# A change to a kernel

A Trainium2 kernel in raw Bass. Each change is traced through the code before it is run; then its result is given, and at the end why.

## The inputs

From the reference program:

~~~python
D_MODEL = 1024
BATCH = 1
SEQ = 2048
DEPTH = 1
CHUNK = 64
Q_BLOCK = 128
EPS = 1e-6
N_HEADS_A = 8
N_KV_A = 2
HEAD_DIM = 64
ROT_DIM = HEAD_DIM // 4
ROPE_THETA = 500000.0
N_IDX_HEADS = 8
IDX_DIM = 32
IDX_ROT_DIM = IDX_DIM // 4
TOPK_MAX = 256
WIDTH_A = N_HEADS_A * HEAD_DIM
POOL_WINDOWS = (2, 4, 8, 16)
N_POOL_GROUPS = 4
POOL_GROUP_DIM = 128
WIDTH_B = N_POOL_GROUPS * POOL_GROUP_DIM
N_BRANCHES = 2
SPLIT_SIZES = (
    WIDTH_A,
    N_KV_A * HEAD_DIM,
    N_KV_A * HEAD_DIM,
    N_IDX_HEADS * IDX_DIM,
    IDX_DIM,
    N_IDX_HEADS,
    WIDTH_A,
    WIDTH_B,
    WIDTH_B,
    N_BRANCHES * D_MODEL,
)
D_IN = int(sum(SPLIT_SIZES))
SPLIT_POINTS = [int(s) for s in np.cumsum(SPLIT_SIZES)[:-1]]
N_Q_HEADS = 8
N_KV_HEADS = 2
GQ = N_Q_HEADS // N_KV_HEADS
WINDOW = 128
BLOCK = 128
ROPE_THETA_2 = 10000.0
D_A = N_Q_HEADS * HEAD_DIM
D_KV = N_KV_HEADS * HEAD_DIM
CHUNK_2 = 128
N_GROUPS = 4
D_B = D_MODEL // 2
GROUP_W = D_B // N_GROUPS
NEG = -1e30
def setup_inputs(seed=0):
    out = dict(first_inputs(seed))
    for name, value in second_inputs(seed + 1).items():
        if name != "x":
            out[name + "_2"] = value
    return out
def setup_inputs(seed=0):
    import zlib
    import numpy as np
    out = dict(_drawn_inputs(seed))
    spreads = {}
    factors = {'norm_g': 5.422,
     'merge_bias': 8.0,
     'q_norm_g': 8.0,
     'k_norm_g': 8.0,
     'g_post_2': 33.744,
     'sinks_2': 200.0,
     'ln_v_g_2': 64.0,
     'ln_v_b_2': 200.0,
     'b_ada_2': 8.0,
     'g_pre_2': 8.0,
     'b_s_2': 33.89,
     'w_proj_a_2': 6.49}
    for name, (base, spread) in spreads.items():
        noise = np.random.default_rng([zlib.crc32(name.encode()), seed]).standard_normal(out[name].shape)
        drawn = base * np.exp(spread * noise) if base else spread * noise
        out[name] = __import__('jax').numpy.asarray(drawn.astype(out[name].dtype))
    for name, factor in factors.items():
        out[name] = (out[name] * factor).astype(out[name].dtype)
    return out
~~~

## The kernel

This version passes the check below. Parts that the changes do not touch are left out, as marked.

~~~python
from contextlib import ExitStack
import numpy as np
import concourse.bass as bass
from concourse import mybir
ALU = mybir.AluOpType
ACT = mybir.ActivationFunctionType
F32 = mybir.dt.float32
F32R = mybir.dt.float32r
BF16 = mybir.dt.bfloat16
F16 = mybir.dt.float16
I32 = mybir.dt.int32
U32 = mybir.dt.uint32
AX = mybir.AxisListType.X
DS = bass.ds
P = 128
SEQ = 2048
D = 1024
T = SEQ // P
KD = D // P
BANK = 512
GROUPS = SEQ // BANK
HD = 64
NH = 8
NKV = 2
REP = NH // NKV
# ... lines 26 to 31 left out
LOWEST = -3.0e38
# ... lines 33 to 35 left out
THIRD = 356
Q2, K2, V2, ZA2, UB2, VB2, ZB2, GA2 = 0, 512, 640, 768, 1280, 1792, 2304, 2816
WINDOWS = (2, 4, 8, 16)
HALO = 16
# ... lines 40 to 43 left out
    for theta, half in FREQS:
        out.append(np.float32(theta) ** (-np.arange(half, dtype=np.float32) / np.float32(half)))
    return [float(v) for v in np.concatenate(out)]
class Counter:
    def __init__(self, eng, sem, base=0):
        self.eng, self.sem, self.base, self.n = eng, sem, base, 0
    def __call__(self, ins):
        ins.then_inc(self.sem, 1)
        self.n += 1
        self.eng.wait_ge(self.sem, self.base + self.n)
# ... lines 54 to 76 left out
        with nc.allow_non_contiguous_dma(reason="a few KB of parameters"):
            sp.dma_start(c.gcol[:], c.norm_g.rearrange("o (k p) -> p (o k)", p=P)).then_inc(gcol_loaded, 16)
    def load_positions(sp):
        with nc.allow_non_contiguous_dma(reason="a few KB of parameters"):
# ... lines 81 to 83 left out
        with nc.allow_non_contiguous_dma(reason="a few KB of parameters"):
# ... lines 85 to 118 left out
        step = Counter(dve, dve_chain)
# ... lines 120 to 126 left out
        parts = [6.28125]
# ... lines 128 to 133 left out
        for part in parts:
# ... lines 135 to 138 left out
        step(nc.vector.scalar_tensor_tensor(out=mirrored[:], in0=ang[:], scalar=-1.0, in1=ang[:],
                                            op0=ALU.mult, op1=ALU.min))
# ... lines 141 to 159 left out
    def step(u):
        for offset, stage in stages:
            t = u - offset
            if 0 <= t < T:
                stage(t, t % 2, t // 2)
# ... lines 165 to 181 left out
def phase_tokens(c, stack, second):
    SCALE, H, PROJECT, HEADS, PACK, TURN = range(6)
    nc = c.nc
    sb, ps, sem = c.alloc(stack, "t2" if second else "t1")
# ... lines 186 to 191 left out
        width = 1280
        half = HD // 2
# ... lines 194 to 196 left out
        width = 3 * THIRD
        half = HD // 8
# ... lines 199 to 223 left out
        unread = sb("unread", [P, BANK], BF16)
# ... lines 225 to 240 left out
    w_loaded = [sem(f"w_loaded{k}") for k in range(KD)]
# ... lines 242 to 253 left out
    SEED = 2
# ... lines 255 to 662 left out
BATCHES = [((15, 11, 5), (13, 9, 7, 3)), ((14, 10, 4), (12, 8, 6, 2))]
NB = 7
NACT = 3
KEYS = 1024
def phase_first(c, stack):
    nc = c.nc
    sb, ps, sem = c.alloc(stack, "p1")
# ... lines 670 to 675 left out
    N_HALF = len(PLACES)
    N_UNITS = 2 * N_HALF
    SLOTS_W, NPR, NO = 3, 4, 4
# ... lines 679 to 681 left out
        half, at = divmod(n, N_HALF)
# ... lines 683 to 693 left out
    TILES = [list(a) + list(b) for a, b in BATCHES]
# ... lines 695 to 698 left out
    IDX_UNITS = [(0, 15), (52, 72)]
    TRY_UNITS = [(15, 52), (72, 106)]
# ... lines 701 to 707 left out
        lo, hi = IDX_UNITS[half]
        return max(0, (hi - lo) * KD * (x + 1 - FROM[half]) // (N_HEADS - FROM[half]))
    def beside_head(half, x, lag):
        lo, hi = IDX_UNITS[half]
        return [n for n in range(lo, hi) if slices(half, x - lag - 1) < (n - lo + 1) * KD <= slices(half, x - lag)]
    def beside_try(half, j):
        lo, hi = TRY_UNITS[half]
# ... lines 715 to 729 left out
    side = sb("side", [P, 2, SEQ], BF16)
# ... lines 731 to 748 left out
    w_loaded = [sem("w_even"), sem("w_odd")]
    w_hi_done, w_lo_done = sem("w_hi_done"), [sem(f"w_lo_done{n}") for n in range(SLOTS_W)]
    unit_done, evac_done, mul_done = sem("unit_done"), sem("evac_done"), sem("mul_done")
    stored = [sem(f"stored{n}") for n in range(NO)]
# ... lines 753 to 764 left out
    with nc.Block() as block:
# ... lines 766 to 848 left out
        def _(pool):
            nc.gpsimd.memset(edge[:], 0.0).then_inc(edge_zero, 1)
            pool.wait_ge(edge_zero, 1)
            nc.gpsimd.memset(edge[0:CHUNK, 2 * P - CHUNK:2 * P], NEG).then_inc(edge_ready, 1)
            for m in range(2 * CHUNKS):
                if not in_index(m):
                    pool.wait_ge(w_hi_done, m + 1)
                    for e in split_try(m):
                        if e % TRIES < TRIES - 1:
                            pool.wait_ge(cand_ready, e + 2)
                    for k in range(0, KD, 2):
                        last = nc.gpsimd.tensor_tensor(w_lo[:, m % SLOTS_W, k:k + 2], w_raw[:, m % 2, k:k + 2],
                                                       f32(w_hi[:, m % SLOTS_W, k:k + 2]), ALU.subtract)
                    last.then_inc(w_lo_done[m % SLOTS_W], 1)
# ... lines 863 to 930 left out
        def _(dve):
# ... lines 932 to 1002 left out
            def make_mask(half, b, step):
# ... lines 1004 to 1014 left out
                nc.vector.scalar_tensor_tensor(out=keep[:, 0:n], in0=ranks[:, 0:n], scalar=room[:, b:b + 1], in1=s,
                                               op0=ALU.is_le, op1=ALU.subtract).then_inc(tied, 1)
# ... lines 1017 to 1042 left out
        def _(pe):
            def products(n, k):
# ... lines 1045 to 1053 left out
                hi, lo = hT[:, 0, k, g * BANK:(g + 1) * BANK], hT[:, 1, k, g * BANK:(g + 1) * BANK]
# ... lines 1055 to 1083 left out
                for k in range(KD):
                    products(n, k)
def phase_attention(c, stack):
# ... lines 1087 to 1097 stand in the diff
    prob = sb("prob", [P, NPROB * REP, SEQ], F32)
    tops = sb("tops", [P, STATS, GROUPS], F32)
    top = sb("top", [P, STATS], F32)
    minus = sb("minus", [P, STATS], F32)
    total = sb("total", [P, STATS], F32)
    inv = sb("inv", [P, STATS], F32)
# ... lines 1104 to 1119 stand in the diff
        n = (i + 1) * P
        return [(k0, min(BANK, n - k0)) for k0 in range(0, n, BANK)]
    KEYS = [sum(i + 1 for i, _ in TURNS[:turn]) for turn in range(N_TURNS + 1)]
    PIECES = [sum(REP * len(pieces(i)) for i, _ in TURNS[:turn]) for turn in range(N_TURNS + 1)]
    TILES = [(turn, j) for turn, (i, _) in enumerate(TURNS) for j in range(i + 1)]
    N_TILES = len(TILES)
    AHEAD = 8
    LAG = 2
    PAIRED = 12
    def packed():
        out, b, col = [], 0, 0
        for i, _ in TURNS:
            n = (i + 1) * P
            if col + n > SEQ:
                b, col = b + 1, 0
            out.append((b, col))
            col += n
        return out
    BINS = packed()
# ... lines 1139 to 1141 left out
        return KEYS[max(t for t in range(N_TURNS) if BINS[t][0] == b) + 1] if b >= 0 else 0
    def place(turn, r):
        b, col = BINS[turn]
# ... lines 1145 to 1147 left out
    def feeding():
# ... lines 1149 to 1152 left out
        for turn, (i, _) in enumerate(TURNS):
# ... lines 1154 to 1156 left out
            for x, (r, m) in enumerate(items):
# ... lines 1158 to 1164 left out
                for q in range(REP) if turn < BATCHED else [r]:
                    exps_at[min(step + 1, KEYS[turn])].append((turn, q))
                inverts_at[min(step + 2, KEYS[turn])].append((turn, r))
        return scores_at, exps_at, inverts_at
    SCORES_AT, EXPS_AT, INVERTS_AT = feeding()
    SCORED_FROM = [min(n for n in range(N_TILES + 1) if any(TURNS[turn][0] == i for turn, _, _ in SCORES_AT[n])) for i in range(T)]
    def weighed_at(n):
        m = n - LAG
        size = 2 if m < PAIRED else 4
        return list(range(m - size + 1, m + 1)) if m >= 0 and m % size == size - 1 else []
    def ended_at(n):
        return [TILES[m][0] for m in weighed_at(n) if TILES[m][1] == TURNS[TILES[m][0]][0]]
    STEPS = N_TILES + LAG + 1
    with nc.Block() as block:
        @block.sync
        def _(sp):
            def load(i):
                s = i % NQ
                if i >= NQ:
                    sp.wait_ge(read, PIECES[2 * (i - NQ + 1)])
                sp.dma_start(f32(qT[:, s]).rearrange("p h t -> p (h t)"), c.qT[i]).then_inc(q_loaded[s], 16)
                sp.dma_start(mask[:, s, 0:(i + 1) * P], c.mask[i * P:(i + 1) * P, 0:(i + 1) * P]).then_inc(q_loaded[s], 16)
            def load_z(turn):
                i, g = TURNS[turn]
                if turn >= 2:
# ... lines 1190 to 1218 stand in the diff
        def _(pool):
            def normalise(turn, r):
                n = (TURNS[turn][0] + 1) * P
                pool.wait_ge(inv_done, negations(turn, r))
                if turn < BATCHED:
                    (at, col), st = place(turn, 0), (turn * REP) % STATS
                    p, f = prob[:, at:at + REP, col:col + n], spread(inv[:, st:st + REP], 2, n)
                else:
                    (at, col), st = place(turn, r), (turn * REP + r) % STATS
                    p, f = prob[:, at, col:col + n], inv[:, st:st + 1].to_broadcast([P, n])
                nc.gpsimd.tensor_tensor(p, p, f, ALU.mult).then_inc(normed, 1)
            for n in range(N_TILES + 1):
                for turn, r in INVERTS_AT[n]:
                    normalise(turn, r)
        @block.vector
        def _(dve):
            def scores(turn, r, m):
# ... lines 1236 to 1240 left out
                if g == 0 and r == 0 and m == 0:
                    dve.wait_ge(q_loaded[i % NQ], 32 * (i // NQ + 1))
# ... lines 1243 to 1245 left out
                nc.vector.tensor_tensor_reduce(out=prob[:, at, col + k0:col + k0 + n], in0=s_ps[unit % NS][:, 0:n],
                                               in1=mask[:, i % NQ, k0:k0 + n], scale=1.0, scalar=LOWEST, op0=ALU.add,
                                               op1=ALU.max, accum_out=tops[:, st, m:m + 1]).then_inc(read, 1)
# ... lines 1249 to 1257 left out
                nc.vector.tensor_reduce(top[:, st:st + 1], tops[:, st, 0:m + 1], AX, ALU.max).then_inc(maxed, 1)
# ... lines 1259 to 1261 left out
            def invert(turn, r):
                head = turn * REP + r
                st = head % STATS
# ... lines 1265 to 1268 left out
                lo = st - r if turn < BATCHED else st
                nc.vector.reciprocal(inv[:, lo:st + 1], total[:, lo:st + 1]).then_inc(inv_done, 1)
            def finish(turn):
                s = turn % 2
                dve.wait_ge(weighed, KEYS[turn + 1])
# ... lines 1274 to 1287 stand in the diff
        @block.scalar
        def _(act):
            def exponential(turn, r):
                n = (TURNS[turn][0] + 1) * P
                head = turn * REP + r
                st, (at, col) = head % STATS, place(turn, r)
                act.wait_ge(negated, negations(turn, r))
                if head >= STATS:
                    before, q = divmod(head - STATS, REP)
                    act.wait_ge(inv_done, negations(before, q))
                p = prob[:, at, col:col + n]
                nc.scalar.activation(p, p, ACT.Exp, bias=minus[:, st:st + 1], scale=SCALE, accum_out=total[:, st:st + 1]
                                     ).then_inc(exped, 1)
            def copy_keys(n):
                act.wait_ge(turned, n + 1)
# ... lines 1303 to 1308 stand in the diff
                copy_keys(n)
        @block.tensor
        def _(pe):
            def scores(turn, r, m):
# ... lines 1313 to 1315 left out
                if g == 0 and r == 0 and m == 0:
                    pe.wait_ge(q_loaded[i % NQ], 32 * (i // NQ + 1))
                    if i % 4 == 0:
                        pe.wait_ge(k_loaded, 16 * (i // 4 + 1))
                if unit >= NS:
                    pe.wait_ge(read, unit - NS + 1)
# ... lines 1322 to 1325 left out
            def turn_keys(n):
# ... lines 1327 to 1329 left out
                if n >= NT:
                    pe.wait_ge(copied, n - NT + 1)
                for r in range(REP):
                    at, col = place(turn, r)
                    last = nc.tensor.transpose(t_ps[n % NT][:, r, :], prob[:, at, col + j * P:col + (j + 1) * P], c.ident[:])
                last.then_inc(turned, 1)
            def weigh(n):
                turn, j = TILES[n]
                i, g = TURNS[turn]
                pe.wait_ge(copied, n + 1)
                if j == 0 and g == 0 and i % 4 == 0:
                    pe.wait_ge(v_loaded, 16 * (i // 4 + 1))
# ... lines 1342 to 1514 stand in the diff
    wa, wb, wo = (c.w_proj_a_2, c.w_proj_b_2, c.w_out_2) if second else (c.w_branch_a, c.w_branch_b, c.w_out)
    x_dram = c.x1 if second else c.x
    out_dram = c.out[0] if second else c.x1
    KB = KD // 2
# ... lines 1519 to 1521 left out
    NO = 4
# ... lines 1523 to 1528 left out
    src = sb("src", [P, 2, BANK], F32)
# ... lines 1530 to 1541 left out
    w_loaded, w_hi_done, w_lo_done = [sem(f"w_loaded{n}") for n in range(KD)], sem("w_hi_done"), sem("w_lo_done")
    raw_loaded = [sem(f"raw_loaded{x}") for x in range(RING)]
    src_loaded, g_loaded = [sem("s_even"), sem("s_odd")], [sem("g_even"), sem("g_odd")]
# ... lines 1545 to 1549 left out
    y_hi_done, y_lo_done, produced, out_done = sem("y_hi_done"), sem("y_lo_done"), sem("produced"), sem("out_done")
    x_loaded, stored = [sem("x_even"), sem("x_odd")], [sem("st_even"), sem("st_odd")]
    squared, meaned, powered, scaled = sem("squared"), sem("meaned"), sem("powered"), sem("scaled")
    ON_DVE = range(0, KD, 2)
    def part(w, k):
# ... lines 1555 to 1557 left out
    def wait_low(eng, x):
        if x in ON_DVE:
            eng.wait_ge(lo_done[0], ON_DVE.index(x) + 1)
# ... lines 1561 to 1564 left out
    def o_ps(t):
        return b_ps[t % NO][:].rearrange("p j n -> p (j n)")
    with nc.Block() as block:
        @block.sync
        def _(sp):
            def load_src(x):
                tg, k = divmod(x, KD)
                cols = slice(tg * BANK, (tg + 1) * BANK)
# ... lines 1573 to 1575 left out
                sp.dma_start(raw(x), branch[:, cols]).then_inc(raw_loaded[x] if x < RING else src_loaded[x % 2], 16)
            def load_weights(n):
                for half, w in enumerate((wa, wb)):
                    sp.dma_start(part(w_raw, n)[:, half * KB:(half + 1) * KB],
                                 w[0, :, n * P:(n + 1) * P].rearrange("(k p) n -> p k n", p=P)).then_inc(w_loaded[n], 16)
            def load_gates(u):
# ... lines 1582 to 1584 left out
                sp.dma_start(gates[:, u % 2], c.gT.rearrange("(b d) p t -> d p b t", b=2)[dc, :, :, tg * BANK:(tg + 1) * BANK]
                             ).then_inc(g_loaded[u % 2], 16)
# ... lines 1587 to 1622 left out
        def _(pool):
            def low(t):
                pool.wait_ge(y_hi_done, t + 1)
                nc.gpsimd.tensor_tensor(y_lo[:, t % 2], tile(t), f32(y_hi[:, t % 2]), ALU.subtract).then_inc(y_lo_done, 1)
            for x in range(GROUPS * KD):
                if x not in ON_DVE:
                    pool.wait_ge(hi_done, x + 1)
                    nc.gpsimd.tensor_tensor(in_lo[:, x % RING], raw(x), f32(in_hi[:, x % RING]), ALU.subtract
                                            ).then_inc(lo_done[1], 1)
            low(0)
            low(1)
            for k in range(1, KD - 1, 2):
                pool.wait_ge(wo_hi_done, k + 1)
                nc.gpsimd.tensor_tensor(part(w_lo, k), part(w_raw, k), f32(part(w_hi, k)), ALU.subtract
                                        ).then_inc(wo_lo_done[k], 1)
            for t in range(T):
                if t >= 1 and t + 1 < T:
                    low(t + 1)
                if second:
                    s = t % 2
                    pool.wait_ge(squared, t + 1)
                    nc.gpsimd.tensor_tensor(stat[:, s, 1:2], stat[:, s, 0:1], c.eps[:, 0:1], ALU.add).then_inc(meaned, 1)
                    pool.wait_ge(meaned, t + 1)
                    nc.gpsimd.tensor_tensor(stat[:, s, 2:3], stat[:, s, 1:2], c.minus_half[:, 0:1], ALU.pow).then_inc(powered, 1)
# ... lines 1647 to 1776 left out
def phase_second(c, stack):
    nc = c.nc
    sb, ps, sem = c.alloc(stack, "p2")
# ... lines 1780 to 1782 left out
    COLUMN = {"z": ZA2, "u": UB2, "b": ZB2, "g": GA2}
# ... lines 1784 to 1787 left out
    N_HALF = len(PLACES)
    N_UNITS = 2 * N_HALF
    SLOTS_W, NPR, NO = 3, 3, 4
    def unit_of(n):
        half, at = divmod(n, N_HALF)
# ... lines 1793 to 1803 left out
    PAIRS = REP // 2
    WIN = 2 * P
    TURNS = [(i, g) for i in range(T) for g in range(NKV)]
# ... lines 1807 to 1809 left out
    NT = 4
# ... lines 1811 to 1813 left out
        return sum(len(key_tiles(i)) for i, _ in TURNS[:turn])
    def turn_at(n, first):
        half, at = divmod(n, N_HALF)
# ... lines 1817 to 1837 left out
    pt = sb("pt", [P, NT, REP, P], F32)
    z = sb("z", [P, 2, PAIRS, P], F32)
    aT = sb("aT", [P, 2, PAIRS, P], F32)
# ... lines 1841 to 1843 left out
    o_ps = ps("o_ps", [P, PAIRS * P])
    h_loaded = [[sem(f"h_loaded{g}{k}") for k in range(KD)] for g in range(UNITS)]
    w_loaded = [sem("w_even"), sem("w_odd")]
# ... lines 1847 to 1849 left out
    stored = [sem(f"stored{n}") for n in range(NO)]
    sv_loaded = [sem("sv_even"), sem("sv_odd")]
    tile_loaded, z_loaded = [sem("tile_even"), sem("tile_odd")], [sem("zl_even"), sem("zl_odd")]
# ... lines 1853 to 1855 left out
    turned, copied, weighed, gated = sem("turned"), sem("copied"), sem("weighed"), sem("gated")
# ... lines 1857 to 1863 left out
    with nc.Block() as block:
# ... lines 1865 to 1889 left out
            def load_z(turn):
                i, g = TURNS[turn]
                for k in (2 * g, 2 * g + 1):
                    n = (i // 8) * N_HALF + PLACES.index((k, (i % 8) // 4))
                    slot, used = out_slot(n)
                    sp.wait_ge(stored[slot], 16 * (used + 1))
                if turn >= 2:
                    sp.wait_ge(gated, turn - 1)
                sp.dma_start(z[:, turn % 2], c.zuT[2 * g:2 * g + 2, :, i * P:(i + 1) * P].rearrange("c p t -> p c t")
                             ).then_inc(z_loaded[turn % 2], 16)
# ... lines 1900 to 1966 left out
        def _(pool):
            def split(m):
                pool.wait_ge(w_hi_done, m + 1)
                nc.gpsimd.tensor_tensor(w_lo[:, m % SLOTS_W], w_raw[:, m % 2], f32(w_hi[:, m % SLOTS_W]), ALU.subtract
                                        ).then_inc(w_lo_done, 1)
            def normalise(turn):
                s, lo = turn % 2, 0 if TURNS[turn][0] else P
                pool.wait_ge(inv_done, turn + 1)
                nc.gpsimd.tensor_tensor(prob[:, s, :, lo:], prob[:, s, :, lo:], spread(inv[:, s], 2, WIN - lo), ALU.mult
                                        ).then_inc(normed, 1)
            for n in range(N_UNITS):
                for m in split_at(n):
                    split(m)
                turn = turn_at(n, SCORES_AT)
                if turn is not None:
                    normalise(turn)
# ... lines 1983 to 2051 left out
            def finish(turn):
                s = turn % 2
                dve.wait_ge(weighed, keys_before(turn + 1))
                dve.wait_ge(z_loaded[s], 16 * (turn // 2 + 1))
                if turn >= 2:
                    dve.wait_ge(a_stored[s], 16 * (turn // 2))
                nc.vector.tensor_tensor(aT[:, s].rearrange("p c t -> p (c t)"), o_ps[:], z[:, s].rearrange("p c t -> p (c t)"),
                                        ALU.mult).then_inc(gated, 1)
# ... lines 2060 to 2084 left out
        def _(pe):
            def products(n):
# ... lines 2087 to 2092 left out
                for k in range(KD):
                    if place == 0:
                        pe.wait_ge(h_loaded[g][k], 16 * (half + 1))
                    hi, lo = hT[:, 0, k, g * BANK:(g + 1) * BANK], hT[:, 1, k, g * BANK:(g + 1) * BANK]
# ... lines 2097 to 2101 left out
            def scores(turn):
                i, g = TURNS[turn]
                s, lo = i % 2, 0 if i else P
# ... lines 2105 to 2113 left out
            def turn_keys(turn):
                i, g = TURNS[turn]
                pe.wait_ge(normed, turn + 1)
                for j, kt in enumerate(key_tiles(i)):
# ... lines 2118 to 2120 left out
                    for r in range(REP):
                        col = (kt - i + 1) * P
                        last = nc.tensor.transpose(t_ps[n % 2][:, r, :], prob[:, turn % 2, r, col:col + P], c.ident[:])
                    last.then_inc(turned, 1)
            def weigh(turn):
                i, g = TURNS[turn]
                tiles = key_tiles(i)
                if turn:
                    pe.wait_ge(gated, turn)
                for j, kt in enumerate(tiles):
                    n = keys_before(turn) + j
                    pe.wait_ge(copied, n + 1)
                    at = kt - i + 1
# ... lines 2134 to 2137 left out
            for n in range(N_UNITS):
# ... lines 2139 to 2142 left out
                if turn is not None:
                    weigh(turn)
                turn = turn_at(n, SCORES_AT)
# ... lines 2146 to 2152 stand in the diff
    (c.x, c.positions, c.norm_g, c.w_in, c.merge_bias, c.q_norm_g, c.k_norm_g, c.pool_w, c.pool_scale,
     c.w_branch_a, c.w_branch_b, c.w_out, c.c_2, c.positions_2, c.w_ada_2, c.b_ada_2, c.g_pre_2, c.g_post_2,
     c.w_in_2, c.sinks_2, c.ln_v_g_2, c.ln_v_b_2, c.w_s_2, c.b_s_2, c.w_proj_a_2, c.w_proj_b_2, c.w_out_2) = ins
    def alloc(stack, prefix):
        def sb(name, shape, dt):
            return stack.enter_context(nc.sbuf_tensor(f"{prefix}_{name}", shape, dt))
        def ps(name, shape):
            return stack.enter_context(nc.psum_tensor(f"{prefix}_{name}", shape, F32))
        def sem(name):
            return nc.alloc_semaphore(f"{prefix}_{name}")
        return sb, ps, sem
    c.alloc = alloc
# ... lines 2165 to 2176 left out
    c.zuT = dram("s_zuT", [12, P, SEQ])
    c.gT = dram("s_gT", [16, P, SEQ])
    c.aT = dram("s_aT", [4, P, SEQ])
    c.bT = dram("s_bT", [4, P, SEQ])
    c.x = c.x.rearrange("o s d -> (o s) d")
    with ExitStack() as keep:
        sb, _, _ = alloc(keep, "keep")
        c.ident = sb("ident", [P, P], F32)
# ... lines 2185 to 2190 left out
        c.pscale = sb("pscale", [P, 4], F32)
# ... lines 2192 to 2196 left out
        c.rcount = sb("rcount", [P, 4, HALO], F32)
        c.ada_a = sb("ada_a", [P, KD], F32)
        c.ada_b = sb("ada_b", [P, KD], F32)
        c.gpost_gate = sb("gpost_gate", [P, D], F32)
        c.wi = sb("wi", [P, T, IH], F32)
        steps = {
# ... lines 2203 to 2209 stand in the diff
            "out2": lambda c, st: phase_output(c, st, True),
        }
        for name in PHASES:
# ... lines 2213 to 2230 left out
~~~

## The check

Each version is built for the chip and then run in the instruction-level simulator with its race detector on. The run must end, and the outputs must be finite and agree with the reference within bounds. A version can fail by a data race, a semaphore race, a deadlock, NaN or inf, wrong values, a read of memory that it has not written, or a refusal by the build. The simulator fills memory that was never written with NaN and refuses most reads of bytes that still belong to an earlier tile.

## Change 1, to the kernel above

~~~diff
--- before.py
+++ after.py
@@ -1087,11 +1087,13 @@
     nc = c.nc
     sb, ps, sem = c.alloc(stack, "a1")
     PAIRS = REP // 2
-    NS, NT, NPT, NPROB = 3, 3, 8, 3
+    NS, NT, NPT, NPROB = 3, 3, 7, 3
     STATS = 64
     BATCHED = 8
     NQ = 3
     qT = sb("qT", [P, NQ, NH, P], F32R)
+    with ExitStack() as shared:
+        w_ada = c.alloc(shared, "a1r")[0]("w_ada", [P, 2 * NKV, SEQ], F32)
     kT = sb("kT", [P, 2 * NKV, SEQ], F32R)
     v = sb("v", [P, T, NKV, HD], F32)
     mask = sb("mask", [P, NQ, SEQ], BF16)
@@ -1104,16 +1106,53 @@
     pt = sb("pt", [P, NPT, REP, P], F32)
     z = sb("z", [P, 2, PAIRS, P], F32)
     aT = sb("aT", [P, 2, PAIRS, P], F32)
+    area = sb("area", [P, 3 * (HALO + 2 * P) + 4 * P], F32)
+    w_pool = sb("w_pool", [P, len(WINDOWS), P], F32)
+    c_col = sb("c_col", [P, KD], F32)
+    c_sig = sb("c_sig", [P, KD], F32)
+    c_act = sb("c_act", [P, KD], F32)
+    bada = sb("bada", [P, 2 * KD], F32)
+    col = sb("col", [P, 2 * KD], F32)
+    gpre = sb("gpre", [P, KD], F32)
+    unread = sb("unread", [P, P], BF16)
     s_ps = [ps(f"s_ps{n}", [P, BANK]) for n in range(NS)]
     t_ps = [ps(f"t_ps{n}", [P, REP, P]) for n in range(NT)]
-    o_ps = [ps(f"o_ps{n}", [P, PAIRS * P]) for n in range(2)]
+    o_ps = ps("o_ps", [P, 2, PAIRS * P])
+    side = ps("side", [P, 2, 2 * P])
     k_loaded, v_loaded = sem("k_loaded"), sem("v_loaded")
     q_loaded, z_loaded = [sem(f"q_loaded{n}") for n in range(NQ)], [sem("z_even"), sem("z_odd")]
     scored, read, maxed, negated, exped = sem("scored"), sem("read"), sem("maxed"), sem("negated"), sem("exped")
     turned, copied, weighed = sem("turned"), sem("copied"), sem("weighed")
     inv_done, normed, gated = sem("inv_done"), sem("normed"), sem("gated")
     stored = [sem("st_even"), sem("st_odd")]
+    c_loaded, g_loaded, sig_done, c_ready = sem("c_loaded"), sem("g_loaded"), sem("sig_done"), sem("c_ready")
+    ada_loaded, rowed, taken, chain, combined = ([sem("ada_even"), sem("ada_odd")], sem("rowed"), sem("taken"),
+                                                 sem("chain"), sem("combined"))
+    wp_loaded, u_loaded, zp_loaded, halo = sem("wp_loaded"), sem("u_loaded"), [sem("zp_even"), sem("zp_odd")], sem("halo")
+    pooled_done, mapped, out_done, p_stored = (sem("pooled_done"), sem("mapped"), sem("out_done"),
+                                               [sem("ps_even"), sem("ps_odd")])
     SCALE = HD ** -0.5
+    WIDE = 2 * P
+    N_ADA = 3 * D // WIDE
+    N_COLS = 2 * D // WIDE
+    N_POOL = len(WINDOWS) * SEQ // WIDE
+    gate_b = area[:, 0:D]
+    u = area[:, 0:HALO + WIDE]
+    runs = [area[:, (n + 1) * (HALO + WIDE):(n + 2) * (HALO + WIDE)] for n in range(2)]
+    zp = [area[:, 3 * (HALO + WIDE) + n * WIDE:3 * (HALO + WIDE) + (n + 1) * WIDE] for n in range(2)]
+    def ada_step(n):
+        return 5 + 2 * n
+    def taken_by(n):
+        return 2 * min(n, N_COLS) + max(n - N_COLS, 0)
+    def pool_step(x):
+        return 40 + 7 * x
+    def pool_place(x):
+        g, j = divmod(x, SEQ // WIDE)
+        return g, j, slice(j * WIDE, (j + 1) * WIDE)
+    def at_step(n, step, count):
+        return [x for x in range(count) if step(x) == n]
+    def pooled_in(g):
+        return runs[WINDOWS[g].bit_length() - 1 & 1][:, HALO:]
     TURNS = [(i, g) for i in range(T) for g in range(NKV)]
     N_TURNS = len(TURNS)
     def pieces(i):
@@ -1190,29 +1229,81 @@
                     sp.wait_ge(gated, turn - 1)
                 sp.dma_start(z[:, turn % 2], c.zuT[2 * g:2 * g + 2, :, i * P:(i + 1) * P].rearrange("c p t -> p c t")
                              ).then_inc(z_loaded[turn % 2], 16)
-            load(0)
-            loaded = NQ
-            for n in range(4):
+            def load_keys(n):
+                if n:
+                    sp.wait_ge(k_loaded, 16 * n)
+                    sp.wait_ge(v_loaded, 16 * n)
+                if n == 2:
+                    sp.wait_ge(rowed, N_ADA)
                 sp.dma_start(f32(kT[:, :, n * BANK:(n + 1) * BANK]),
                              c.kT[:, :, n * BANK:(n + 1) * BANK].rearrange("j p t -> p j t")).then_inc(k_loaded, 16)
                 sp.dma_start(v[:, 4 * n:4 * n + 4].rearrange("p t g w -> p t (g w)"),
                              c.v1[4 * n:4 * n + 4].rearrange("t p n -> p t n")).then_inc(v_loaded, 16)
-                if n == 0:
-                    load(1)
-                    load(2)
-                    load_z(0)
-                    load_z(1)
-                sp.wait_ge(k_loaded, 16 * (n + 1))
-                sp.wait_ge(v_loaded, 16 * (n + 1))
+            def load_ada(n):
+                if n >= 2:
+                    sp.wait_ge(rowed, n - 1)
+                for r in range(2):
+                    sp.dma_start(w_ada[:, 2 * (n % 2) + r, 2 * BANK:].rearrange("p (k n) -> p k n", n=WIDE),
+                                 c.w_ada_2[0, r * BANK:(r + 1) * BANK, n * WIDE:(n + 1) * WIDE].rearrange("(k p) n -> p k n", p=P)
+                                 ).then_inc(ada_loaded[n % 2], 16)
+            def load_pool(x):
+                g, j, cols = pool_place(x)
+                sp.wait_ge(halo, g + 1)
+                if x:
+                    sp.wait_ge(pooled_done, x)
+                if j:
+                    sp.dma_start(u, c.zuT[4 + g][:, j * WIDE - HALO:(j + 1) * WIDE]).then_inc(u_loaded, 16)
+                else:
+                    sp.dma_start(u[:, HALO:], c.zuT[4 + g][:, cols]).then_inc(u_loaded, 16)
+                if x >= 2:
+                    sp.wait_ge(p_stored[x % 2], 16 * (x // 2))
+                sp.dma_start(zp[x % 2], c.zuT[8 + g][:, cols]).then_inc(zp_loaded[x % 2], 16)
+            def store_pool(x):
+                g, _, cols = pool_place(x)
+                sp.wait_ge(out_done, x + 1)
+                sp.dma_start(c.bT[g][:, cols], zp[x % 2]).then_inc(p_stored[x % 2], 16)
+            def beside(n):
+                for x in at_step(n, ada_step, N_ADA):
+                    if x + 2 < N_ADA:
+                        load_ada(x + 2)
+                if n == ada_step(N_ADA) + 1:
+                    load_keys(2)
+                if n == ada_step(N_ADA) + 9:
+                    load_keys(3)
+                for x in at_step(n + 5, pool_step, N_POOL):
+                    load_pool(x)
+                for x in at_step(n - 5, pool_step, N_POOL):
+                    store_pool(x)
+            load(0)
+            loaded = NQ
+            load_keys(0)
+            load(1)
+            load(2)
+            load_z(0)
+            load_z(1)
+            with nc.allow_non_contiguous_dma(reason="a few KB of parameters"):
+                sp.dma_start(c_col[:], c.c_2.rearrange("o (k p) -> p (o k)", p=P)).then_inc(c_loaded, 16)
+                load_ada(0)
+                load_ada(1)
+                sp.dma_start(bada[:], c.b_ada_2[0:1, 0:2 * D].rearrange("o (k p) -> p (o k)", p=P)).then_inc(g_loaded, 16)
+                sp.dma_start(gpre[:], c.g_pre_2.rearrange("o (k p) -> p (o k)", p=P)).then_inc(g_loaded, 16)
+                sp.dma_start(w_pool[:], c.pool_w[0].rearrange("g c d -> c g d")).then_inc(wp_loaded, 16)
+            load_keys(1)
+            sp.dma_start(gate_b, c.b_ada_2[0:1, 2 * D:3 * D].to_broadcast([P, D])).then_inc(g_loaded, 16)
+            sp.dma_start(c.gpost_gate[:], c.g_post_2.to_broadcast([P, D])).then_inc(g_loaded, 16)
             for turn, (i, g) in enumerate(TURNS):
                 while loaded < T and SCORED_FROM[loaded] <= KEYS[turn + 1] + LAG + 8:
                     load(loaded)
                     loaded += 1
+                for n in range(KEYS[turn] + LAG + 1 if turn else 0, KEYS[turn + 1] + LAG + 1):
+                    beside(n)
                 sp.wait_ge(gated, turn + 1)
                 sp.dma_start(c.aT[2 * g:2 * g + 2, :, i * P:(i + 1) * P].rearrange("c p t -> p c t"), aT[:, turn % 2]
                              ).then_inc(stored[turn % 2], 16)
                 if turn + 2 < N_TURNS:
                     load_z(turn + 2)
+            for s in (0, 1):
+                sp.wait_ge(p_stored[s], 16 * N_POOL // 2)
             for s in (0, 1):
                 sp.wait_ge(stored[s], 16 * T)
         @block.gpsimd
@@ -1274,14 +1365,82 @@
                 dve.wait_ge(z_loaded[s], 16 * (turn // 2 + 1))
                 if turn >= 2:
                     dve.wait_ge(stored[s], 16 * (turn // 2))
-                nc.vector.tensor_tensor(aT[:, s].rearrange("p c t -> p (c t)"), o_ps[s][:], z[:, s].rearrange("p c t -> p (c t)"),
+                nc.vector.tensor_tensor(aT[:, s].rearrange("p c t -> p (c t)"), o_ps[:, s], z[:, s].rearrange("p c t -> p (c t)"),
                                         ALU.mult).then_inc(gated, 1)
+            step = Counter(dve, chain)
+            def take(n):
+                dve.wait_ge(rowed, n + 1)
+                if n == N_COLS:
+                    dve.wait_ge(g_loaded, 16 * 4)
+                for j in range(2 if n < N_COLS else 0):
+                    if n or j:
+                        dve.wait_ge(taken, taken_by(n) + j)
+                    nc.vector.tensor_tensor_reduce(out=unread[:], in0=side[:, n % 2, j * P:(j + 1) * P], in1=c.ident[:], scale=1.0,
+                                                   scalar=0.0, op0=ALU.mult, op1=ALU.add,
+                                                   accum_out=col[:, 2 * n + j:2 * n + j + 1]).then_inc(taken, 1)
+                if n >= N_COLS:
+                    part = gate_b[:, (n - N_COLS) * WIDE:(n - N_COLS + 1) * WIDE]
+                    nc.vector.tensor_tensor(part, side[:, n % 2], part, ALU.add).then_inc(taken, 1)
+            def combine():
+                dve.wait_ge(taken, taken_by(N_ADA))
+                step(nc.vector.tensor_tensor(bada[:], bada[:], col[:], ALU.add))
+                nc.vector.tensor_copy(c.ada_b[:], bada[:, 0:KD])
+                nc.vector.scalar_tensor_tensor(out=c.ada_a[:], in0=bada[:, KD:2 * KD], scalar=1.0, in1=gpre[:], op0=ALU.add,
+                                               op1=ALU.mult)
+                nc.vector.tensor_tensor(c.gpost_gate[:], c.gpost_gate[:], gate_b, ALU.mult).then_inc(combined, 1)
+            def clear_halo(g):
+                if g:
+                    dve.wait_ge(pooled_done, g * SEQ // WIDE)
+                else:
+                    dve.wait_ge(combined, 1)
+                nc.vector.memset(u[:, 0:HALO], 0.0).then_inc(halo, 1)
+            def pool(x):
+                g, j, _ = pool_place(x)
+                width = WINDOWS[g]
+                dve.wait_ge(u_loaded, 16 * (x + 1))
+                if x:
+                    dve.wait_ge(mapped, x)
+                src, span, n = u, 1, 0
+                while span < width:
+                    lo = 2 * span - 1
+                    dst = runs[n % 2]
+                    step(nc.vector.tensor_tensor(dst[:, lo:], src[:, lo:], src[:, lo - span:HALO + WIDE - span], ALU.add))
+                    src, span, n = dst, span * 2, n + 1
+                out = pooled_in(g)
+                last = nc.vector.scalar_tensor_tensor(out=out, in0=src[:, HALO:], scalar=1.0 / width, in1=u[:, HALO:],
+                                                      op0=ALU.mult, op1=ALU.subtract)
+                if j == 0:
+                    step(last)
+                    step(nc.vector.tensor_tensor(out[:, 0:width], src[:, HALO:HALO + width], c.rcount[:, g, 0:width], ALU.mult))
+                    last = nc.vector.tensor_tensor(out[:, 0:width], out[:, 0:width], u[:, HALO:HALO + width], ALU.subtract)
+                last.then_inc(pooled_done, 1)
+            def finish_pool(x):
+                g, _, _ = pool_place(x)
+                dve.wait_ge(mapped, x + 1)
+                dve.wait_ge(zp_loaded[x % 2], 16 * (x // 2 + 1))
+                nc.vector.scalar_tensor_tensor(out=zp[x % 2], in0=side[:, x % 2], scalar=c.pscale[:, g:g + 1], in1=zp[x % 2],
+                                               op0=ALU.mult, op1=ALU.mult).then_inc(out_done, 1)
+            def beside(n):
+                for x in at_step(n - 2, ada_step, N_ADA):
+                    take(x)
+                if n == ada_step(N_ADA) + 2:
+                    combine()
+                    clear_halo(0)
+                for x in at_step(n, pool_step, N_POOL):
+                    pool(x)
+                    if (x + 1) % (SEQ // WIDE) == 0 and x + 1 < N_POOL:
+                        clear_halo((x + 1) // (SEQ // WIDE))
+                for x in at_step(n - 4, pool_step, N_POOL):
+                    finish_pool(x)
+            dve.wait_ge(sig_done, 1)
+            nc.vector.tensor_tensor(c_act[:], c_col[:], c_sig[:], ALU.mult).then_inc(c_ready, 1)
             for n in range(STEPS + 1):
                 if n < N_TILES:
                     for turn, r, m in SCORES_AT[n]:
                         scores(turn, r, m)
                     for turn, r in INVERTS_AT[n]:
                         invert(turn, r)
+                beside(n)
                 if n:
                     for turn in ended_at(n - 1):
                         finish(turn)
@@ -1303,6 +1462,8 @@
                 if n >= NPT:
                     act.wait_ge(weighed, n - NPT + 1)
                 nc.scalar.activation(pt[:, n % NPT], t_ps[n % NT][:], ACT.Copy).then_inc(copied, 1)
+            act.wait_ge(c_loaded, 16)
+            nc.scalar.activation(c_sig[:], c_col[:], ACT.Sigmoid).then_inc(sig_done, 1)
             for n in range(N_TILES):
                 for turn, r in EXPS_AT[n]:
                     exponential(turn, r)
@@ -1342,173 +1503,40 @@
                 if j == 0 and turn >= 2:
                     pe.wait_ge(gated, turn - 1)
                 for half, p in ((0, slice(0, HD)), (1, slice(HD, P))):
-                    last = nc.tensor.matmul(o_ps[turn % 2][p], v[:, j, g, :], pt[:, n % NPT, half::2, :],
+                    last = nc.tensor.matmul(o_ps[p, turn % 2], v[:, j, g, :], pt[:, n % NPT, half::2, :],
                                             start=(j == 0), stop=(j == i))
                 last.then_inc(weighed, 1)
+            def ada(n):
+                if n == 0:
+                    pe.wait_ge(c_ready, 1)
+                else:
+                    pe.wait_ge(taken, taken_by(n - 1))
+                pe.wait_ge(ada_loaded[n % 2], 32 * (n // 2 + 1))
+                for k in range(KD):
+                    at = 2 * BANK + k % 4 * WIDE
+                    last = nc.tensor.matmul(side[:, n % 2], c_act[:, k:k + 1].to_broadcast([P, P]),
+                                            w_ada[:, 2 * (n % 2) + k // 4, at:at + WIDE], start=(k == 0), stop=(k == KD - 1))
+                last.then_inc(rowed, 1)
+            def map_pool(x):
+                g, _, _ = pool_place(x)
+                if x == 0:
+                    pe.wait_ge(wp_loaded, 16)
+                    pe.wait_ge(taken, taken_by(N_ADA))
+                elif x >= 2:
+                    pe.wait_ge(out_done, x - 1)
+                pe.wait_ge(pooled_done, x + 1)
+                nc.tensor.matmul(side[:, x % 2], w_pool[:, g], pooled_in(g), start=True, stop=True).then_inc(mapped, 1)
             for n in range(STEPS):
                 if n < N_TILES:
                     for turn, r, m in SCORES_AT[n]:
                         scores(turn, r, m)
                     turn_keys(n)
+                for x in at_step(n, ada_step, N_ADA):
+                    ada(x)
+                for x in at_step(n - 2, pool_step, N_POOL):
+                    map_pool(x)
                 for m in weighed_at(n):
                     weigh(m)
-def phase_pool(c, stack):
-    nc = c.nc
-    sb, ps, sem = c.alloc(stack, "pl")
-    G = len(WINDOWS)
-    N_ADA = 3 * D // BANK
-    NW = 5
-    u = sb("u", [P, G, HALO + SEQ], F32)
-    z = sb("z", [P, G, SEQ], F32)
-    run = sb("run", [P, 2, HALO + SEQ], F32)
-    pooled = sb("pooled", [P, SEQ], F32)
-    w = sb("w", [P, G, P], F32)
-    wada = sb("wada", [P, NW, KD, BANK], F32)
-    c_col = sb("c_col", [P, KD], F32)
-    c_sig = sb("c_sig", [P, KD], F32)
-    c_act = sb("c_act", [P, KD], F32)
-    bada = sb("bada", [P, 2 * KD], F32)
-    col = sb("col", [P, 2 * KD], F32)
-    unread = sb("unread", [P, P], BF16)
-    gpre = sb("gpre", [P, KD], F32)
-    m_ps = ps("m_ps", [P, SEQ])
-    row = [ps(f"row{n}", [P, BANK]) for n in range(4)]
-    c_loaded, w_loaded, halo = sem("c_loaded"), sem("w_loaded"), sem("halo")
-    u_loaded, z_loaded = [sem(f"u_loaded{g}") for g in range(G)], [sem(f"z_loaded{g}") for g in range(G)]
-    ada_loaded = [sem(f"ada_loaded{n}") for n in range(N_ADA)]
-    sig_done, c_ready, rowed, taken = sem("sig_done"), sem("c_ready"), sem("rowed"), sem("taken")
-    chain, pooled_done, mapped, out_done, stored = (sem("chain"), sem("pooled_done"), sem("mapped"), sem("out_done"),
-                                                    sem("stored"))
-    GATE = 4
-    with nc.Block() as block:
-        @block.sync
-        def _(sp):
-            def load_ada(n):
-                if n >= NW:
-                    sp.wait_ge(rowed, n - NW + 1)
-                sp.dma_start(wada[:, n % NW], c.w_ada_2[0, :, n * BANK:(n + 1) * BANK].rearrange("(k p) n -> p k n", p=P)
-                             ).then_inc(ada_loaded[n], 16)
-            def load_u(g):
-                sp.dma_start(u[:, g, HALO:], c.zuT[4 + g]).then_inc(u_loaded[g], 16)
-            def load_z(g):
-                sp.dma_start(z[:, g], c.zuT[8 + g]).then_inc(z_loaded[g], 16)
-            load_u(0)
-            with nc.allow_non_contiguous_dma(reason="a few KB of parameters"):
-                sp.dma_start(w[:], c.pool_w[0].rearrange("g c d -> c g d")).then_inc(w_loaded, 16)
-                sp.dma_start(c_col[:], c.c_2.rearrange("o (k p) -> p (o k)", p=P)).then_inc(c_loaded, 16)
-                sp.dma_start(bada[:], c.b_ada_2[0:1, 0:2 * D].rearrange("o (k p) -> p (o k)", p=P)).then_inc(c_loaded, 16)
-                sp.dma_start(gpre[:], c.g_pre_2.rearrange("o (k p) -> p (o k)", p=P)).then_inc(c_loaded, 16)
-            load_ada(0)
-            load_u(1)
-            load_z(0)
-            load_ada(1)
-            load_u(2)
-            load_z(1)
-            load_ada(2)
-            load_u(3)
-            load_z(2)
-            load_z(3)
-            for n in range(3, N_ADA):
-                load_ada(n)
-            for g in range(G):
-                sp.wait_ge(out_done, g + 1)
-                sp.dma_start(c.bT[g], z[:, g]).then_inc(stored, 16)
-                if g == 1:
-                    gate_b, g_post = u[:, 0, 0:D], u[:, 0, D:2 * D]
-                    sp.dma_start(gate_b, c.b_ada_2[0:1, 2 * D:3 * D].to_broadcast([P, D])).then_inc(c_loaded, 16)
-                    sp.dma_start(g_post, c.g_post_2.to_broadcast([P, D])).then_inc(c_loaded, 16)
-            sp.wait_ge(stored, 16 * G)
-        @block.gpsimd
-        def _(pool):
-            nc.gpsimd.memset(u[:, :, 0:HALO], 0.0).then_inc(halo, 1)
-        @block.scalar
-        def _(act):
-            act.wait_ge(c_loaded, 16 * 3)
-            nc.scalar.activation(c_sig[:], c_col[:], ACT.Sigmoid).then_inc(sig_done, 1)
-        @block.vector
-        def _(dve):
-            step = Counter(dve, chain)
-            def pool_group(g):
-                width = WINDOWS[g]
-                if g == 0:
-                    dve.wait_ge(halo, 1)
-                dve.wait_ge(u_loaded[g], 16)
-                src, span, n = u[:, g], 1, 0
-                while span < width:
-                    lo = 2 * span - 1
-                    dst = run[:, n % 2]
-                    step(nc.vector.tensor_tensor(dst[:, lo:], src[:, lo:], src[:, lo - span:HALO + SEQ - span], ALU.add))
-                    src, span, n = dst, span * 2, n + 1
-                if g:
-                    dve.wait_ge(mapped, g)
-                step(nc.vector.scalar_tensor_tensor(out=pooled[:], in0=src[:, HALO:], scalar=1.0 / width, in1=u[:, g, HALO:],
-                                                    op0=ALU.mult, op1=ALU.subtract))
-                step(nc.vector.tensor_tensor(pooled[:, 0:width], src[:, HALO:HALO + width], c.rcount[:, g, 0:width], ALU.mult))
-                nc.vector.tensor_tensor(pooled[:, 0:width], pooled[:, 0:width], u[:, g, HALO:HALO + width], ALU.subtract
-                                        ).then_inc(pooled_done, 1)
-            def finish(g):
-                dve.wait_ge(mapped, g + 1)
-                dve.wait_ge(z_loaded[g], 16)
-                nc.vector.scalar_tensor_tensor(out=z[:, g], in0=m_ps[:], scalar=c.pscale[:, g:g + 1], in1=z[:, g],
-                                               op0=ALU.mult, op1=ALU.mult).then_inc(out_done, 1)
-            def columns(n):
-                dve.wait_ge(rowed, n + 1)
-                for j in range(4):
-                    if n or j:
-                        dve.wait_ge(taken, 4 * n + j)
-                    nc.vector.tensor_tensor_reduce(out=unread[:], in0=row[n % 4][:, j * P:(j + 1) * P], in1=c.ident[:], scale=1.0,
-                                                   scalar=0.0, op0=ALU.mult, op1=ALU.add,
-                                                   accum_out=col[:, 4 * n + j:4 * n + j + 1]).then_inc(taken, 1)
-            for g in range(G):
-                pool_group(g)
-                if g == 0:
-                    dve.wait_ge(sig_done, 1)
-                    nc.vector.tensor_tensor(c_act[:], c_col[:], c_sig[:], ALU.mult).then_inc(c_ready, 1)
-                else:
-                    finish(g - 1)
-                    columns(g - 1)
-            finish(G - 1)
-            columns(G - 1)
-            gate_b, g_post = u[:, 0, 0:D], u[:, 0, D:2 * D]
-            dve.wait_ge(taken, 4 * GATE)
-            step(nc.vector.tensor_tensor(bada[:], bada[:], col[:], ALU.add))
-            nc.vector.tensor_copy(c.ada_b[:], bada[:, 0:KD])
-            nc.vector.scalar_tensor_tensor(out=c.ada_a[:], in0=bada[:, KD:2 * KD], scalar=1.0, in1=gpre[:], op0=ALU.add, op1=ALU.mult)
-            dve.wait_ge(rowed, N_ADA)
-            dve.wait_ge(c_loaded, 16 * 5)
-            for n in range(2):
-                part = slice(n * BANK, (n + 1) * BANK)
-                last = nc.vector.tensor_tensor(gate_b[:, part], row[(GATE + n) % 4][:], gate_b[:, part], ALU.add)
-            step(last)
-            nc.vector.tensor_tensor(c.gpost_gate[:], g_post, gate_b, ALU.mult)
-        @block.tensor
-        def _(pe):
-            def ada(n):
-                pe.wait_ge(ada_loaded[n], 16)
-                if n >= 4:
-                    pe.wait_ge(taken, 4 * (n - 3))
-                for k in range(KD):
-                    last = nc.tensor.matmul(row[n % 4][:], c_act[:, k:k + 1].to_broadcast([P, P]), wada[:, n % NW, k, :],
-                                            start=(k == 0), stop=(k == KD - 1))
-                last.then_inc(rowed, 1)
-            def pool_map(g):
-                pe.wait_ge(pooled_done, g + 1)
-                if g:
-                    pe.wait_ge(out_done, g)
-                for j in range(GROUPS):
-                    cols = slice(j * BANK, (j + 1) * BANK)
-                    last = nc.tensor.matmul(m_ps[:, cols], w[:, g], pooled[:, cols], start=True, stop=True)
-                last.then_inc(mapped, 1)
-            pe.wait_ge(w_loaded, 16)
-            for g in range(G - 1):
-                pool_map(g)
-                if g == 0:
-                    pe.wait_ge(c_ready, 1)
-                ada(g)
-            ada(3)
-            pool_map(G - 1)
-            ada(4)
-            ada(5)
 def phase_output(c, stack, second):
     nc = c.nc
     sb, ps, sem = c.alloc(stack, "o2" if second else "o1")
@@ -2146,7 +2174,7 @@
                 if turn is not None:
                     scores(turn)
                 products(n)
-PHASES = ["tok1", "proj1", "att1", "pool", "out1", "tok2", "second", "out2"]
+PHASES = ["tok1", "proj1", "att1", "out1", "tok2", "second", "out2"]
 def build_program(nc, ins, out):
     c = Ctx()
     c.nc, c.out = nc, out
@@ -2203,7 +2231,6 @@
             "tok1": lambda c, st: phase_tokens(c, st, False),
             "proj1": phase_first,
             "att1": lambda c, st: phase_attention(c, st),
-            "pool": lambda c, st: phase_pool(c, st),
             "out1": lambda c, st: phase_output(c, st, False),
             "tok2": lambda c, st: phase_tokens(c, st, True),
             "second": phase_second,
~~~

### Trace

1. The diff, hunk by hunk.
- Head of `phase_attention`: NPT goes 8 to 7; `w_ada` [P,4,SEQ] F32 is allocated and released just before `kT`.
- Buffers: adds `area`, `w_pool`, `c_col`, `c_sig`, `c_act`, `bada`, `col`, `gpre`, `unread`. In PSUM, `o_ps` becomes one [P,2,256] tensor and `side` [P,2,256] is new. New semaphores and step functions appear.
- Sync: `load_keys`, `load_ada`, `load_pool`, `store_pool`, `beside`, and final waits on `p_stored`.
- Vector: `take`, `combine`, `clear_halo`, `pool`, `finish_pool`; `finish` reads `o_ps[:, s]`.
- Scalar: one Sigmoid. Tensor: `ada`, `map_pool`, and `weigh` into `o_ps[p, turn % 2]`.
- `phase_pool` and its entries in PHASES and steps are removed.

2. Do `w_ada` and `kT` clash? Both take 4*2048*4 = 32768 bytes. `w_ada` is used only from column `2 * BANK` = 1024. `load_keys(0)` and `load_keys(1)` write columns 0 to 1023, while `load_keys(2)` has `sp.wait_ge(rowed, N_ADA)` with N_ADA = 3072/256 = 12. The twelfth `rowed` follows the last read of `w_ada`, so the overlap is ordered. Whether the builder objects to a handle whose scope has closed is not shown.

3. Ada ring. `load_ada(0)` fills rows 0,1 and `load_ada(1)` rows 2,3. `load_ada(2)` waits `rowed` 1, and `load_ada(11)` waits `rowed` 10. Each parity gets 32 per trip; `ada(n)` waits `32 * (n // 2 + 1)`, and a parity's next loads follow its `rowed`, so no count mixes two trips. For k=5 the matmul reads row 2*(n%2)+1 at 1024+256, which holds source rows 640 to 767. This is right.

4. Taken counts. Trips 0 to 7 add two each and trips 8 to 11 add one: 20 = `taken_by(12)`. `ada(1)` waits 0, `ada(2)` waits 2, `ada(11)` waits `taken_by(10)` = 18. The half being overwritten is therefore always consumed. `col` gets columns 0 to 15. The gate part needs `g_loaded` 64, and exactly four DMAs increment it.

5. Area reuse. It has 3*272+512 = 1328 columns; `gate_b` covers 0 to 1023, hence u, both runs and part of zp[0]. `combine` ends with `combined`, `clear_halo(0)` waits for it, and `load_pool(0)` waits `halo` 1. Ordered.

6. Pool arithmetic. Width 2: dst is runs[0], and out is runs[(2-1)&1] = runs[1]. Width 4: the last dst is runs[1], out runs[0]. Width 8: last dst runs[0], out runs[1]. Width 16: last dst runs[1], out runs[0]. At span 8, lo is 15 and the shifted read starts at 7, which span 4 wrote from 7. Values are read from column 16. `Counter` waits separate dependent adds; `mapped` x protects the runs from the previous matmul, and `pooled_done` x protects u. For j=0 the first columns use `rcount`; for j>0 the DMA brings 16 real halo columns. Trip 31 is group 3, j=7, and reads columns 1776 to 2047.

7. zp ring. `load_pool(x)` waits `p_stored[x%2]` at 16*(x//2), the store of x-2. The final wait is 16*32//2 = 256, which is 16 stores per parity. It closes.

8. Can SP block the rest? KEYS[2i] = i(i+1), and N_TILES = 272. DVE `pool(x)` is at 40+7x, with its load at SP step 35+7x. SP reaches step KEYS[t]+3 after turn t-1 is gated, which happens at DVE step KEYS[t]+5 at the latest, below the earliest blocked pool step KEYS[t]+8. `store_pool(31)` is at 262, inside SP's last step, 274. `load_keys(2)` at step 30 waits for PE step 27, whose load was issued at SP step 23; tile i=8 starts its own turn only at KEYS[16] = 72. The body of `feeding` is left out, so exact score steps are unseen, but the margin is wide. No cycle is found.

9. NPT = 7. A batch ending at m is weighed at step m+2, when m-3 tiles are weighed. The copy of tile m needs m-6, and that of m+2 needs m-4. Both are met.

10. SBUF. The phase adds 5312+2048+512 and drops 2048, a net 5824 bytes. Its visible tensors sum to 192192 bytes; the full keep set is left out, so the total cannot be formed, but about 20 KB remains for it under 208 KiB.

11. Operands and first writes. `c_col` is loaded before Sigmoid by `c_loaded`, `c_act` is gated by `c_ready`, and `w_pool` by `wp_loaded`. `finish_pool` takes one PSUM and one SBUF tensor, which is legal.

12. PSUM banks. `s_ps` takes three and `t_ps` three; `o_ps` is 2*256*4 = 2 KiB, one bank, as is `side`. Total eight. Does `start` damage a neighbour? Turn t's group is complete before t+1 starts, and the two partition halves lie in different quadrants. Sums survive.

13. Do engines meet within a bank? `finish(turn)` waits `weighed` at KEYS[turn+1] and reads `o_ps[:, s]` on all quadrants. PE's next turn waits only under `if j == 0 and turn >= 2: pe.wait_ge(gated, turn - 1)`. For turn 3 that is `gated` 2, so turns 0 and 1 are finished and turn 2 need not be. PE may write `o_ps[p, 1]` while DVE reads `o_ps[:, 0]`: disjoint columns, same bank and quadrants. The `copied` wait in `weigh` concerns ACT and orders nothing against `finish(2)`. In the Trainium skill's PSUM page, a TensorE write and a VectorE read in one bank and quadrant collide even at disjoint columns, and guarding must be by bank.

14. The same in `side`. `take(0)` reads `side[:, 0]` at DVE step 7 after `rowed` 1; `ada(1)` writes `side[:, 1]` at PE step 7 with `taken` at least 0. Nothing orders them. `ada(2)` waits `taken` 2 and leaves `take(1)` free. In the pool part, `map_pool(x)` waits `pooled_done` x+1, which DVE issues after `finish_pool(x-1)`, so that pairing is ordered.

15. Weighing. Ring counts, halo, aliasing and turn order hold. What remains is the bank sharing of `o_ps` and of `side` during the ada trips, where waits protect halves and not the bank. The first pairs met are `take(0)` with `ada(1)` and `finish(turn)` with the next turn's weighing. If the detector judges by bytes alone the version would pass; judged by bank, the forecast is a bank conflict.

Verdict before the run: it fails with a data race (chance of passing: 42 in 100).

### Result

The version failed with a data race.

~~~text
PsumBankConflict: PSUM bank conflict (core 0): DVE READ(a1_o_ps) and the earlier PE WRITE(a1_o_ps) both use PSUM bank 6, partitions 0-31, and nothing orders them: the earlier instruction is PE instruction #4667 and engine DVE is only synchronized with PE instructions through #4666.
Prior Instruction I-13139 :  PE Matmult wait:S[a1_copied]>=2 out=[dt.float32@a1_o_ps_set+256:[[512, 64], [1, 256]]] in=[dt.float32@a1_pt_set+512:[[3584, 128], [256, 2], [1, 128]], dt.float32@a1_v_set+64:[[2048, 128], [1, 64]]] start_tensor_calc=True stop_tensor_calc=True tile_size=(128, 64) tile_position=(0, 0) 
Current Instruction I-10080 : DVE TensorTensor wait:S[a1_z_even]>=16 out=[dt.float32@a1_aT_set:[[512, 128], [1, 256]]] in=[dt.float32@a1_o_ps_set:[[512, 128], [1, 256]], dt.float32@a1_z_set:[[512, 128], [1, 256]]] op=AluOpType.mult  update:S[a1_gated]++1
~~~

## Trying a fix

Step 13 found it: PE #4667 writes `a1_o_ps` at +256 for turn 1, while turn 0's DVE read is synchronized only through #4666. Step 14's `side` slip needs mending too. Whole-bank waits are needed; `finish` must precede the next step's `scores`, or `gated` closes a cycle.

~~~diff
--- before.py
+++ after.py
@@ -1442,7 +1442,6 @@
                         invert(turn, r)
                 beside(n)
-                if n:
-                    for turn in ended_at(n - 1):
-                        finish(turn)
+                for turn in ended_at(n):
+                    finish(turn)
         @block.scalar
         def _(act):
@@ -1501,6 +1500,6 @@
                 if j == 0 and g == 0 and i % 4 == 0:
                     pe.wait_ge(v_loaded, 16 * (i // 4 + 1))
-                if j == 0 and turn >= 2:
-                    pe.wait_ge(gated, turn - 1)
+                if j == 0 and turn:
+                    pe.wait_ge(gated, turn)
                 for half, p in ((0, slice(0, HD)), (1, slice(HD, P))):
                     last = nc.tensor.matmul(o_ps[p, turn % 2], v[:, j, g, :], pt[:, n % NPT, half::2, :],
@@ -1511,5 +1510,5 @@
                     pe.wait_ge(c_ready, 1)
                 else:
-                    pe.wait_ge(taken, taken_by(n - 1))
+                    pe.wait_ge(taken, taken_by(n))
                 pe.wait_ge(ada_loaded[n % 2], 32 * (n // 2 + 1))
                 for k in range(KD):
~~~

Every turn's first weighing now follows the previous `finish`, and every ada trip follows the previous `take`, so neither bank has an unordered reader. The new risk is a deadlock. Within step n, PE issues `scores(n)` before weighing, and DVE reaches `finish` after `scores(n)` and `beside(n)`, so no cycle appears. The last tile, 271, ends at step 273, inside both loops. Left-out waits and later faults, hidden until now, remain the doubt. Chance of passing: 85 in 100.

The patched version passed the check.

The run confirms the whole-bank waits and the earlier `finish`, and shows no deadlock or later fault; it was not run on a chip. The patch cures both places. It gives up weighing a new turn, or starting an ada trip, while DVE still reads the bank's other half. `map_pool` needs no change, being ordered through `pooled_done`. No hunk was tested alone, so the need to move `finish` rests on the code.

## Why change 1 failed

The deciding rule is in the Trainium skill's PSUM page: two engines in one bank and quadrant collide even at disjoint columns. A chip would be exposed to PSUM_COLLISION and wrong reads (not run). Before the change `o_ps` was two tensors, likely in separate banks, so a wait that guarded one of them was enough.

The trace in hindsight. The forecast was right. Step 13 decided it, with the right cause. It took turn 3 as its example; the message caught the earlier case, turn 1, which has no `gated` wait at all. The result settles step 15's doubt: for two engines in one PSUM bank and quadrant, the detector judges by bank and not by bytes. The build accepted the closed scope doubted in step 2. Step 8 leaned on the left-out body of `feeding`, and step 10 on a keep set not fully printed; the patched version's pass bears out step 10, and step 8 only with `finish` moved one step earlier. Step 14's second fault in `side` was not named by the message. The patched version does not have it, since `ada(n)` waits for `taken_by(n)`.

To carry over. When PSUM double buffers come to share one bank and quadrant, recheck every wait that guarded a half: one engine's access to one half must be ordered against another engine's access to the other, from the first turn on.
